# A change to a kernel

A Trainium2 kernel in Tile. Each change is traced through the code before it is run; then its result is given, and at the end why.

## The inputs

From the reference program:

~~~python
D_MODEL = 1024
BATCH = 1
SEQ = 256
DEPTH = 1
CHUNK = 64
D_MIX = D_MODEL
CONV_WIDTH = D_MIX // 2
CONV_GROUPS = 8
CONV_K = 3
HGRN_WIDTH = D_MIX - CONV_WIDTH
HGRN_HEADS = 4
HGRN_DK = HGRN_WIDTH // HGRN_HEADS
HGRN_DV = HGRN_WIDTH // HGRN_HEADS
N_PROJ_SLOTS = 7
PROJ_WIDTH = 3 * CONV_WIDTH + 4 * HGRN_WIDTH
MEM_LEN = 256
XATTN_HEADS = 4
XATTN_HEAD_DIM = D_MODEL // XATTN_HEADS
N_GROUPS = 4
EXPERTS_PER_GROUP = 4
N_EXPERTS = N_GROUPS * EXPERTS_PER_GROUP
TOPK_IN_GROUP = 2
D_EXPERT = D_MODEL // 2
EPS = 1e-6
D_RNN = 1344
LRU_BLOCKS = 4
LRU_BLOCK_W = D_RNN // LRU_BLOCKS
CONV_W = 4
LRU_C = 8.0
N_HEADS = 16
HEAD_DIM = 64
N_KV_GROUPS = 4
HEADS_PER_GROUP = N_HEADS // N_KV_GROUPS
CMP_BLOCK = 32
CMP_STRIDE = 16
SEL_BLOCK = 64
N_SELECT = 16
WINDOW = 512
PHI_HIDDEN = 256
Q_BLOCK = 32
SEL_FORCED = 1e4
NEG_INF = -1e30
REL_BUCKETS = 32
REL_MAX_DIST = 128
D_FF = 4 * D_MODEL
NORM_EPS = 1e-6
Q_W = N_HEADS * HEAD_DIM
KV_W = N_KV_GROUPS * HEAD_DIM
def setup_inputs(seed=0):
    out = dict(first_inputs(seed))
    for name, value in second_inputs(seed + 1).items():
        if name != "x":
            out[name + "_2"] = value
    return out
def setup_inputs(seed=0):
    import zlib
    import numpy as np
    out = dict(_drawn_inputs(seed))
    spreads = {}
    factors = {'hgrn_norm': 3.069,
     'xattn_norm': 8.0,
     'mem_norm': 8.0,
     'b_group': 59.445,
     'b_expert': 24.98,
     'gate_a_b_2': 8.0,
     'gate_x_b_2': 5.295,
     'phi_k_pe_2': 8.0,
     'phi_v_pe_2': 3.624,
     'q_norm_2': 8.0,
     'kc_norm_2': 8.0,
     'ks_norm_2': 8.0,
     'kw_norm_2': 8.0,
     'ffn_norm': 5.204}
    for name, (base, spread) in spreads.items():
        noise = np.random.default_rng([zlib.crc32(name.encode()), seed]).standard_normal(out[name].shape)
        drawn = base * np.exp(spread * noise) if base else spread * noise
        out[name] = __import__('jax').numpy.asarray(drawn.astype(out[name].dtype))
    for name, factor in factors.items():
        out[name] = (out[name] * factor).astype(out[name].dtype)
    return out
~~~

## The kernel

This version passes the check below. Parts that the changes do not touch are left out, as marked.

~~~python
import math
from contextlib import ExitStack
import numpy as np
import concourse.bass as bass
import concourse.tile as tile
from concourse import mybir
F32 = mybir.dt.float32
F32R = mybir.dt.float32r
I32 = mybir.dt.int32
AF = mybir.ActivationFunctionType
OP = mybir.AluOpType
AX = mybir.AxisListType
D = 1024
T = 256
# ... lines 15 to 20 stand in the diff
RAWM = 8
WBUFS = 3
RW = 112
def _col(v, w=128):
    return np.ascontiguousarray(np.asarray(v).reshape(-1, w).T)
def _act(x):
    return np.ascontiguousarray(np.asarray(x).reshape(T, KT, 128).transpose(2, 1, 0)).reshape(128, KT * T)
def _wchunks(w, n, p=128):
    k, m = w.shape
    return np.ascontiguousarray(w.reshape(k // p, p, m // n, n).transpose(2, 1, 0, 3)).reshape(m // n, p, (k // p) * n)
def _achunks(w, n, kt):
    k, m = w.shape
    a = w.reshape(k // (128 * kt), kt, 128, m // n, n).transpose(3, 0, 2, 1, 4)
    return np.ascontiguousarray(a).reshape(m // n, k // (128 * kt), 128, kt * n)
VEC = {}
def _vec_layout():
    at = 0
    for name, n in (("mix_norm", 8), ("xattn_norm", 8), ("mem_norm", 8), ("ffn_norm", 8), ("final_norm", 8),
                    ("norm_mix", 8), ("norm_mlp", 8), ("conv_w", 12), ("lb", 8), ("hgrn_norm", 4),
                    ("conv_w2", 48), ("conv_b2", 12), ("ga_b", 12), ("gx_b", 12), ("lam", 12),
                    ("q_norm", 1), ("kc_norm", 1), ("ks_norm", 1), ("kw_norm", 1), ("k_pe", 16), ("v_pe", 16)):
        VEC[name] = (at, n)
        at += n
    return at
NVEC = _vec_layout()
CST = {}
def _cst_layout():
    at = 0
    for name, n in (("ident", 128), ("before", 128), ("ones", 128), ("iota", 128), ("b64", 128),
                    ("lev", 7 * 64), ("half", 2), ("late", 1), ("vc", 4)):
        CST[name] = (at, n)
        at += n
    return at
NCST = _cst_layout()
def _bucket(d):
    d = np.maximum(d, 0)
    df = np.maximum(d.astype(np.float32), np.float32(1.0))
    large = 16 + (np.log(df / np.float32(16)) / np.float32(math.log(8.0)) * np.float32(16)).astype(np.int32)
    return np.where(d < 16, d, np.minimum(large, 31))
def _constants():
    c = np.zeros((128, NCST), np.float32)
    def put(name, a):
        o, n = CST[name]
        c[: a.shape[0], o:o + a.shape[1]] = a
    p = np.arange(128)
    put("ident", np.eye(128, dtype=np.float32))
    put("before", (p[:, None] < p[None, :]).astype(np.float32))
    put("ones", np.ones((128, 128), np.float32))
    put("iota", np.broadcast_to(p[None, :].astype(np.float32), (128, 128)))
    put("b64", (p[:, None] // 64 == p[None, :] // 64).astype(np.float32))
    lev = np.zeros((128, 7, 64), np.float32)
    for i, h in enumerate(LEVELS):
        t = p[(p // h) % 2 == 1]
        lev[:, i, :] = (p[:, None] // (2 * h) == t[None, :] // (2 * h)) & ((p[:, None] // h) % 2 == 0)
    lev[:, 6, :] = (p < 64)[:, None]
    put("lev", lev.reshape(128, -1))
    put("half", (p[:, None] // 64 == np.arange(2)[None, :]).astype(np.float32))
    put("late", (p >= 31).astype(np.float32)[:, None])
    put("vc", (np.arange(60)[:, None] // 15 == np.arange(4)[None, :]).astype(np.float32))
    m = np.arange(384)
    dist = m - 127
    b = np.zeros((33, 384), np.float32)
    b[_bucket(dist), m] = (dist >= 0)
    b[32] = np.where(dist >= 0, 0.0, NEG)
    return c, b
def layout(i):
    i = {k: np.asarray(v) for k, v in i.items()}
    f = {}
    f["xT"] = _act(i["x"][0])
    f["memT"] = _act(i["mem"][0])
    f["cst"], f["bkt"] = _constants()
    v = np.zeros((128, NVEC), np.float32)
    def put(name, a):
        o, n = VEC[name]
        assert a.shape[1] == n
        v[: a.shape[0], o:o + n] = a
    for n in ("mix_norm", "xattn_norm", "mem_norm", "ffn_norm", "final_norm"):
        put(n, _col(i[n]))
    put("norm_mix", _col(i["norm_mix_2"]))
    put("norm_mlp", _col(i["norm_mlp_2"]))
# ... lines 101 to 123 left out
    for n in ("w_gate", "w_up"):
# ... lines 125 to 164 left out
class Squares:
    def __init__(self, k):
        self.k, self.acc = k, k.small.tile([128, 2, 256], F32, name="sqa", tag="sqa")
    def add(self, c, src, gains=None):
        nc = self.k.nc
        sq = self.k.small.tile([128, 2, 256], F32, name="sq", tag="sq") if c else self.acc
        if gains is None:
            nc.scalar.activation(sq, src, AF.Square)
        else:
            for i in range(2):
                nc.scalar.activation(sq[:, i, :], src[:, i, :], AF.Square, scale=gains[i])
        if c:
            nc.vector.tensor_add(self.acc, self.acc, sq)
    def sum(self):
        k, acc = self.k, self.acc
        ps = k.bank("squares")
# ... lines 181 to 184 left out
    def rms(self, tag):
        return self.k.rsqrt(self.sum(), D, 2, tag)
class K:
# ... lines 188 to 191 left out
    def pool(self, name, bufs=1, es=None, **kw):
# ... lines 193 to 197 left out
        return self.ps.tile([128, 512], F32, name=name, tag="bank")
# ... lines 199 to 201 left out
    def cst(self, name, j=0, n=None, w=128):
        o, m = CST[name]
        return self.csts[:w, o + j:o + j + (m if n is None else n)]
# ... lines 205 to 208 left out
        raw = pool[0].tile([128, 1024], F32, name="raw", tag=pool[1])
# ... lines 210 to 213 left out
        raw = self.load(src, p, m) if raw is None else raw
# ... lines 215 to 221 left out
    def s4(self, name, shape=(4, 256), p=128, dtype=F32):
        return self.s4p.tile([p, *shape], dtype, name=name, tag="s4")
    def s2(self, name, shape=(2, 256), p=128, dtype=F32):
        return self.s2p.tile([p, *shape], dtype, name=name, tag="s2")
    def split(self, dst, k, src, gain=None, imm=None):
# ... lines 227 to 233 left out
        else:
            g = imm if gain is None else gain
            nc.scalar.activation(hi, src, AF.Copy if gain is None else AF.Identity, scale=g)
            nc.vector.scalar_tensor_tensor(lo, src, g, hi.bitcast(F32), op0=OP.mult, op1=OP.subtract)
# ... lines 238 to 245 left out
        at = xs if callable(xs) else lambda k: (xs[:p, k, 0:256], xs[:p, k, 256:512])
# ... lines 247 to 249 left out
        ps = self.bank()
# ... lines 251 to 254 left out
        ps = [self.bank() for _ in range(2)]
# ... lines 256 to 264 left out
    def rsqrt(self, ps, n, count, tag, p=128):
        pool, b = (self.lp, 1) if count > 8 else (self.small, 2)
        v = pool.tile([p, count], F32, name="rsv", tag=f"rsv{count}", bufs=b)
        self.nc.vector.tensor_scalar(v, ps, 1.0 / n, EPS, op0=OP.mult, op1=OP.add)
        return self.root(v, pool, b, tag)
    def root(self, v, pool, b, tag):
# ... lines 271 to 277 left out
        nc.vector.tensor_scalar(t, t, -0.5, 1.5, op0=OP.mult, op1=OP.add)
        nc.vector.tensor_mul(y, s, t)
        return y
    def bcast(self, ps, col):
        self.nc.tensor.transpose(ps, col, self.cst("ident"))
    def row(self, r, tag):
        nc = self.nc
        ps = self.bank()
        for t in range(2):
            self.bcast(ps[:, t * 128:t * 128 + 128], r[:, t:t + 1].to_broadcast([128, 128]))
# ... lines 288 to 290 left out
    def evac(self, out, ps, row):
        p, n = out.shape[0], out.shape[1]
        self.nc.vector.tensor_mul(out, ps, row[:p, None, :].to_broadcast([p, n, 256]))
# ... lines 294 to 305 left out
        self.ps = self.pool("ps", 8, space=bass.MemoryType.PSUM)
# ... lines 307 to 317 left out
        ps = self.bank()
        for _ in range(3):
            self.nc.tensor.matmul(ps, z[:, 0:128], z, start=True, stop=True)
    def constants(self):
        self.csts = self.const.tile([128, NCST], F32, name="csts")
        self.nc.sync.dma_start(out=self.csts, in_=self.a["cst"])
# ... lines 324 to 334 left out
    def normed(self, xs, x, gain, sq, c):
        for k in (2 * c, 2 * c + 1):
            self.split(xs, k, x[:, k, :], self.vec(gain, k))
        if sq is not None:
            sq.add(c, x[:, 2 * c:2 * c + 2, :])
    def norm(self, x, gain):
        xs = self.act_tile()
        sq = Squares(self)
        for c in range(4):
            self.normed(xs, x, gain, sq, c)
        return xs, sq
# ... lines 346 to 359 left out
    def hgrn(self, q, kk, sg, v, lb, oml, sl, ys):
        nc, vec, cst = self.nc, self.vec, self.cst
# ... lines 362 to 365 left out
        box = {}
        lev = cst("lev").rearrange("p (l t) -> p l t", l=7).bitcast(I32)
        def begin():
# ... lines 369 to 376 left out
            nc.vector.tensor_tensor_scan(fl(c), fl(rm), fl(la), 0.0, op0=OP.mult, op1=OP.add)
# ... lines 378 to 383 left out
        def diagonal():
            for half in range(2):
# ... lines 386 to 390 left out
                nc.vector.copy_predicated(box["sd8"][:, 4 * half:4 * half + 4, :],
                                          cst("ident").bitcast(I32)[:, None, :].to_broadcast([128, 4, 128]),
                                          ps.rearrange("p (n t) -> p n t", n=4))
        def put(level, h, kt, qt):
# ... lines 395 to 401 left out
            nc.vector.copy_predicated(out, mask[:, None].to_broadcast([128, 8, 64 // h, h]), ps.rearrange("p (n b i) -> p n b i", n=8, i=h))
        def level(n, h):
# ... lines 404 to 406 left out
            mid = v3(c)[:, :, 0, h - 1:h].to_broadcast([128, 512 // h, h])
# ... lines 408 to 413 left out
        def chunks():
            c = box["c"]
            er, ef = self.s4("er"), self.s4("ef")
            nc.vector.tensor_sub(ch(er), ch(c)[:, :, :, 63:64].to_broadcast([128, 4, 4, 64]), ch(c))
# ... lines 418 to 424 left out
            nc.vector.tensor_mul(k7[:, :, 0, :], ch(kt)[:, :, 0, :], ch(ef)[:, :, 1, 63:64].to_broadcast([128, 4, 64]))
            nc.vector.tensor_copy(k7[:, :, 1, :], ch(kt)[:, :, 1, :])
            nc.vector.tensor_mul(q7[:, :, 0, :], ch(q)[:, :, 2, :], ch(ef)[:, :, 2, :])
            nc.vector.tensor_mul(q7[:, :, 1, :], qt.rearrange("p (h j) i -> p h j i", j=2)[:, :, 1, :], ch(ef)[:, :, 2, 63:64].to_broadcast([128, 4, 64]))
# ... lines 429 to 452 left out
        def norm():
            o, osq = box["o"]
            ps = self.bank()
            for t in range(2):
                for i in range(4):
                    nc.tensor.matmul(ps[:, t * 4 + i:t * 4 + i + 1], osq[:, i, t * 128:t * 128 + 128], cst("ones", 0, 1), start=True, stop=True)
            box["r"] = self.rsqrt(ps[:, 0:8], 128, 8, "h")
        def finish():
            (o, _), r = box["o"], box["r"]
            for b in range(2):
                ps = self.bank()
                for i in range(2):
                    for t in range(2):
                        h = 2 * b + i
                        self.bcast(ps[:, i * 256 + t * 128:i * 256 + t * 128 + 128], r[:, t * 4 + h:t * 4 + h + 1].to_broadcast([128, 128]))
                for i in range(2):
                    h = 2 * b + i
                    nc.vector.scalar_tensor_tensor(o[:, h, :], o[:, h, :], vec("hgrn_norm", h), ps[:, i * 256:i * 256 + 256], op0=OP.mult, op1=OP.mult)
# ... lines 471 to 478 left out
    def mixer_and_memory(self):
        nc, vec = self.nc, self.vec
        w_in, a = self.a["w_in"], self.a
        xs, sq = self.act_tile(), Squares(self)
        z, sg, kk, q = (self.s4(n) for n in ("z", "sg", "kk", "q"))
        ps = self.bank()
# ... lines 485 to 490 left out
        ps = ps.rearrange("p (n t) -> p n t", n=2)
        self.constants()
        for c in range(4):
            sq.add(c, self.x[:, 2 * c:2 * c + 2, :])
        col = sq.rms("a")
        ps = ps, self.pair(w_in, 18, xs)
# ... lines 497 to 502 left out
        box = {}
# ... lines 504 to 523 left out
        def mkeys(c):
            ps = box["mk", c] = self.pair(a["w_mk"], 2 * c, box["m"][0])
            if c == 0:
                box["mcol"] = box["m"][1].rms("m")
# ... lines 528 to 548 left out
        def silu():
            sl = box["sl"] = self.s4("sl")
            nc.scalar.activation(sl, box["g"], AF.Silu)
        def conv():
            u = box["cc"]
            cv = box["cv"] = self.s4("cv")
            for i in range(4):
                nc.scalar.activation(cv[:, i, :], u[:, i, :], AF.Copy, scale=vec("conv_w", 8 + i))
                nc.vector.scalar_tensor_tensor(cv[:, i, 1:], u[:, i, :255], vec("conv_w", 4 + i), cv[:, i, 1:], op0=OP.mult, op1=OP.add)
                nc.vector.scalar_tensor_tensor(cv[:, i, 2:], u[:, i, :254], vec("conv_w", i), cv[:, i, 2:], op0=OP.mult, op1=OP.add)
# ... lines 559 to 566 left out
        main += [lazily("cb", 0, 0), after(lazily("cb", 0, 1), branch), lazily("g", 20, 0), after(lazily("g", 20, 1), silu)]
# ... lines 568 to 580 left out
    def xattn(self, xs, sq, mk, mv, then, early):
        nc, cst = self.nc, self.cst
# ... lines 583 to 588 left out
        def scores(h):
            q = qt[h]
            ss = self.bank()
            for t in range(2):
                for i in range(2):
                    nc.tensor.matmul(ss[:, t * 256:t * 256 + 256], q[:, i, t * 128:t * 128 + 128], mk[h // 2][:, 2 * (h % 2) + i, :], start=i == 0, stop=i == 1)
            s3 = ss.rearrange("p (t m) -> p t m", t=2)
            st = self.small.tile([128, 3, 2], F32, name="xst")
            nc.vector.tensor_reduce(st[:, 0, :], s3, AX.X, OP.max)
            nc.vector.tensor_scalar_mul(st[:, 0, :], st[:, 0, :], -1.0 / 16)
            p = pp[h] = self.s2("xp")
            for t in range(2):
                nc.scalar.activation(p[:, t, :], s3[:, t, :], AF.Exp, scale=1.0 / 16, bias=st[:, 0, t:t + 1], accum_out=st[:, 1, t:t + 1])
            nc.vector.reciprocal(st[:, 2, :], st[:, 1, :])
            for t in range(2):
                nc.vector.tensor_scalar_mul(p[:, t, :], p[:, t, :], st[:, 2, t:t + 1])
        def turn(h):
            pt = self.bank()
            for j in range(2):
                for t in range(2):
                    nc.tensor.transpose(pt[:, j * 256 + t * 128:j * 256 + t * 128 + 128], pp[h][:, t, j * 128:j * 128 + 128], cst("ident"))
            pp[h] = self.s2("xpt")
            nc.scalar.copy(pp[h], pt.rearrange("p (t m) -> p t m", t=2))
        def mix(h):
            po = self.bank()
            for i in range(2):
                for j in range(2):
                    nc.tensor.matmul(po[:, i * 256:i * 256 + 256], mv[j][:, h * 256 + i * 128:h * 256 + i * 128 + 128], pp[h][:, j, :], start=j == 0, stop=j == 1)
            self.split(os_, 2 * h, po.rearrange("p (t m) -> p t m", t=2))
        acc = []
        def outs(k):
            if not acc:
                acc.extend(self.bank("acc") for _ in range(4))
            wh, wl = self.weights(self.a["w_o"][k], 1, D)
            early()
            for m in range(8):
                self.wo(acc, wh, wl, os_, k, m)
        qp = [self.pair(self.a["w_q"], 0, xs)]
        r = sq.rms("x")
        self.warm(AF.Exp)
        qp.append(self.pair(self.a["w_q"], 2, xs))
        row = self.row(r, "x")
        qp.append(self.pair(self.a["w_q"], 4, xs))
        for h in range(2):
            qt[h] = self.s2("xq")
            self.evac(qt[h], qp[h], row)
        scores(0)
        qt[2] = self.s2("xq")
        self.evac(qt[2], qp[2], row)
        query(3)
        turn(0)
        scores(1)
        mix(0)
        turn(1)
        scores(2)
        outs(0)
        mix(1)
        outs(1)
        turn(2)
        scores(3)
        self.warm(AF.Sqrt)
        outs(2)
        mix(2)
        outs(3)
        turn(3)
        outs(4)
        mix(3)
        outs(5)
        last = [self.weights(self.a["w_o"][k], 1, D) for k in (6, 7)]
        out = self.xp.tile([128, KT, 256], F32, name="x", tag="x")
        for c in range(4):
            for m in (2 * c, 2 * c + 1):
                for k in (6, 7):
                    self.wo(acc, *last[k - 6], os_, k, m)
            o = slice(2 * c, 2 * c + 2)
            nc.vector.tensor_add(out[:, o, :], acc[c].rearrange("p (n t) -> p n t", n=2), x[:, o, :])
            then(c, out)
        return out
    def wo(self, acc, wh, wl, os_, k, m):
        self.mm3(acc[m // 2][:, m % 2 * 256:m % 2 * 256 + 256], wh[:, 0, m * 128:m * 128 + 128], wl[:, 0, m * 128:m * 128 + 128],
                 os_[:, k, 0:256], os_[:, k, 256:512], k == 0 and m % 2 == 0, k == 7 and m % 2 == 1, skip_group_check=True)
    def first(self, out, e, best):
        nc = self.nc
# ... lines 672 to 679 stand in the diff
        nc, const = self.nc, self.const
        wr = self.wr = const.tile([128, KT, 20], F32, name="wr")
        br = self.br = const.tile([128, 20], F32, name="br")
        a = self.a["br"]
        nc.sync.dma_start(out=wr, in_=self.a["wr"].rearrange("p (k n) -> p k n", k=KT))
        nc.sync.dma_start(out=br, in_=bass.AP(tensor=a.tensor, offset=a.offset, ap=[[0, 128], [1, 20]]))
        self.desc = const.tile([128, 4], F32, name="desc")
        nc.vector.tensor_scalar(self.desc, self.cst("iota", 0, 4), -1.0, 4.0, op0=OP.mult, op1=OP.add)
        nc.vector.tensor_mul(wr, wr, self.vec("ffn_norm", 0, 8)[:, :, None].to_broadcast([128, KT, 20]))
    def logits(self, ps, c, x):
        for k in (2 * c, 2 * c + 1):
            for t in range(2):
                self.nc.tensor.matmul(ps[:, t * 32:t * 32 + 20], x[:, k, t * 128:t * 128 + 128], self.wr[:, k, :],
                                      start=k == 0 and t == 0, stop=k == KT - 1 and t == 1, skip_group_check=True)
    def route(self, ps, col, rest):
        nc, cst, mp = self.nc, self.cst, self.mp
        t4 = lambda n: mp.tile([128, 2, 4], F32, name=n)
        t1 = lambda n: mp.tile([128, 2], F32, name=n)
        bc = lambda t: t[:, :, None].to_broadcast([128, 2, 4])
# ... lines 699 to 705 stand in the diff
        ps = self.bank()
        mm = nc.tensor.matmul
        mm(ps[:, 0:8], cst("before"), oh.rearrange("p t g -> p (t g)"), start=True, stop=False, skip_group_check=True)
# ... lines 709 to 720 stand in the diff
            nc.vector.tensor_sub(e, lg[:, :, 0:4], bc(gm))
            nc.scalar.activation(e, e, AF.Exp)
            nc.vector.tensor_reduce(s, e, AX.X, OP.add)
            nc.vector.reciprocal(gp, s)
            le = lg[:, :, 4:20].rearrange("p t (g j) -> p t g j", g=4)
            sel = mp.tile([128, 2, 4, 4], F32, name="r_sel")
            for t in range(2):
                nc.vector.tensor_mul(sel[:, t], le[:, t], oh[:, t, :, None].to_broadcast([128, 4, 4]))
            es, e2, oh1, oh2 = t4("r_es"), t4("r_e2"), t4("r_oh1"), t4("r_oh2")
            em, p1, p2 = t1("r_em"), t1("r_p1"), t1("r_p2")
            nc.vector.tensor_reduce(es, sel.rearrange("p t g j -> p t j g"), AX.X, OP.add)
            nc.vector.tensor_reduce(em, es, AX.X, OP.max)
            nc.vector.tensor_sub(es, es, bc(em))
            nc.scalar.activation(es, es, AF.Exp)
            nc.vector.tensor_reduce(p1, es, AX.X, OP.max)
            self.first(oh1, es, p1)
            nc.vector.scalar_tensor_tensor(e2, oh1, -2.0, es, op0=OP.mult, op1=OP.add)
            nc.vector.tensor_reduce(p2, e2, AX.X, OP.max)
            self.first(oh2, e2, p2)
            nc.vector.tensor_add(p1, p1, p2)
            nc.vector.reciprocal(p1, p1)
            nc.vector.tensor_mul(p1, p1, gp)
            nc.vector.tensor_add(oh1, oh1, oh2)
            nc.vector.tensor_mul(oh1, oh1, es)
            nc.vector.tensor_mul(p1, p1, col)
            comb = mp.tile([128, 2, 5], F32, name="r_comb")
# ... lines 747 to 753 stand in the diff
        banks, waiting = {}, []
        def turn(c, xg):
            if c % 2 == 0:
                for t in range(2):
                    banks[t] = self.bank()
            for t in range(2):
                for i in range(2):
                    at = (c % 2 * 2 + i) * 128
                    nc.tensor.transpose(banks[t][:, at:at + 128], xg[:, i, t * 128:t * 128 + 128], cst("ident"))
            if c % 2:
                o = slice(c // 2 * 512, c // 2 * 512 + 512)
                for t in range(2):
                    nc.scalar.copy(tok[:, 0, t, o], banks[t])
                    nc.vector.tensor_sub(tok[:, 1, t, o], banks[t], tok[:, 0, t, o].bitcast(F32))
        def add(c, x):
            if waiting:
                turn(*waiting.pop())
            if c < 4:
                xg = self.s2("xgain")
                for i in range(2):
# ... lines 774 to 789 stand in the diff
        pt = self.s4("pt", dtype=F32R)
        cw = self.mp.tile([128, 4, 5], F32, name="cw")
        ps = self.bank()
        for g in range(4):
            for t in range(2):
                nc.tensor.matmul(ps[:, g * 8:g * 8 + 5], pm[:, t, g, :].bitcast(F32), comb[:, t, :], start=t == 0, stop=t == 1)
        nc.vector.tensor_copy(cw, ps[:, 0:32].rearrange("p (g j) -> p g j", g=4)[:, :, 0:5])
        for c in range(2):
            ps = self.bank()
            for i in range(2):
                for t in range(2):
                    nc.tensor.transpose(ps[:, i * 256 + t * 128:i * 256 + t * 128 + 128], pm[:, t, 2 * c + i, :].bitcast(F32), cst("ident"))
            nc.scalar.copy(pt[:, 2 * c:2 * c + 2, :], ps.rearrange("p (i t) -> p i t", i=2))
        return cw, pt
    def gather(self, tok, pm):
        nc = self.nc
        xg = [self.act_tile().rearrange("p (k h) i -> p k h i", h=2) for _ in range(2)]
        for k in range(KT):
            for part in range(2):
                ps = self.bank()
                for t in range(2):
                    nc.tensor.matmul(ps, tok[:, part, t, k * 128:k * 128 + 128], pm[:, t].rearrange("p g i -> p (g i)"), start=t == 0, stop=t == 1)
                (nc.scalar.copy if part else nc.vector.tensor_copy)(xg[k // 4][:, k % 4, part, :], ps)
        return xg
    def experts(self, xg, slots, base, x, then, ahead):
        nc, cst, mp, mm = self.nc, self.cst, self.mp, self.nc.tensor.matmul
        gu, hid, ht, po, ye, box = {}, {}, {}, {}, {}, {}
        def rows(e, n):
            g = e // 4
            ps = gu[e, n] = self.bank(n)
            for c in range(4):
                wh, wl = self.weights(self.a[n][e, c], 2, 512, raw=ahead.pop((n, e, c), None))
                for k in range(2):
                    xh, xl = (xg[c // 2][:, 2 * (c % 2) + k, i, g * 128:g * 128 + 128] for i in range(2))
# ... lines 824 to 839 stand in the diff
            for f in range(4):
                nc.tensor.transpose(ps[:, f * 128:f * 128 + 128], hid[e][:, f * 128:f * 128 + 128], cst("ident"))
            ht[e] = self.s4("ht", (2, 512), dtype=F32R)
            nc.scalar.copy(ht[e][:, 0, :], ps)
            nc.vector.tensor_sub(ht[e][:, 1, :], ps, ht[e][:, 0, :].bitcast(F32))
        def down(e):
            g, j = divmod(e, 4)
            if j == 0:
                po[g] = [self.bank("po") for _ in range(2)]
            for c in range(2):
                for d in range(2):
                    wh, wl = self.weights(self.a["w_down"][e, c, d], 2, 512)
                    for k in range(2):
                        f = 2 * d + k
                        hh, hl = (ht[e][:, i, f * 128:f * 128 + 128] for i in range(2))
                        self.mm3(po[g][c], hh, hl, wh[:, k, :], wl[:, k, :], j == 0 and f == 0, j == 3 and f == 3)
                if j == 3:
                    y = ye[g, c] = self.s4("ye", (2, 512), dtype=F32R)
                    nc.scalar.copy(y[:, 0, :], po[g][c])
                    nc.vector.tensor_sub(y[:, 1, :], po[g][c], y[:, 0, :].bitcast(F32))
        def back(g):
            out = []
            for c in range(4):
                ps = self.bank()
                out.append(ps)
                for i in range(2):
                    at = (2 * (c % 2) + i) * 128
                    for part in range(2):
                        mm(ps[:, i * 256:i * 256 + 256], ye[g, c // 2][:, part, at:at + 128], box["pt"][:, g, :], start=part == 0, stop=part == 1)
            for c, ps in enumerate(out):
                o = slice(2 * c, 2 * c + 2)
# ... lines 871 to 880 stand in the diff
            turn(e)
            if e < 15:
                up(e + 1)
            down(e)
        back(3)
# ... lines 886 to 896 stand in the diff
            run(128, self.x, lambda c, x: None, {}, [(self.s4p, "s4")])
        run(0, x3, then, ahead, self.raws + [rawm] * RAWM)
        self.x = x3
    def bias_rows(self):
        nc = self.nc
        rb = self.small.tile([33, 16], F32, name="rb", bufs=1)
        nc.sync.dma_start(out=rb, in_=self.a["rb"])
        bkt = self.s4("bkt", (384,), p=33)
        nc.sync.dma_start(out=bkt, in_=self.a["bkt"])
        ps = self.bank()
        nc.tensor.matmul(ps[:16, :384], rb, bkt, start=True, stop=True)
        u = self.s4("ub", (384,), p=16)
        nc.vector.tensor_copy(u, ps[:16, :384])
        self.ud = self.dram.tile([16, 384], F32, name="ubd")
        nc.gpsimd.dma_start(out=self.ud, in_=u)
    def bias_table(self, g):
        tp = self.s4("tp")
        ud = self.ud
        self.nc.sync.dma_start(out=tp, in_=bass.AP(tensor=ud.tensor, offset=ud.offset + 4 * 384 * g, ap=[[1, 128], [384, 4], [1, 256]]))
        return tp
    def block_bias(self):
        nc = self.nc
        bc = self.lp.tile([128, 2, 4, 4, 15], F32, name="bc")
        nc.gpsimd.memset(bc[:, 0], NEG)
        for g in range(4):
            tp = self.bias_table(g)
            nc.gpsimd.tensor_copy(bc[:, 0, :, g, 0:7], tp[:, :, 96::-16])
            nc.gpsimd.tensor_copy(bc[:, 1, :, g, :], tp[:, :, 224::-16])
        return bc
    def compress(self, s, kc, out):
        nc, vec, lp, cst = self.nc, self.vec, self.lp, self.cst
        box = {}
        def blocks():
            z = self.s4("zz")
            zg = z.rearrange("p (i h) t -> p h i t", h=2)
            for c in range(2):
                for h in range(2):
                    nc.gpsimd.dma_start(out=zg[c * 64:c * 64 + 64, h, :, 0:256 - c], in_=kc[h * 64:h * 64 + 64, :, c:256])
            b = box["b"] = self.s4("blk", (16, 60))
            for j in range(16):
                nc.vector.tensor_scalar_add(b[:, j, :].rearrange("p (g n) -> p g n", g=4), z[:, :, 2 * j:2 * j + 225:16], vec(s + "_pe", j))
        def hidden(c):
            if c == 0:
                box["ps"] = self.bank()
            w = self.load(self.a[f"p{s}1"][c]).rearrange("p (j n) -> p j n", j=4)
            for j in range(4):
                for m in range(2):
                    nc.tensor.matmul(box["ps"][:, m * 64:m * 64 + 60], w[:, j, m * 128:m * 128 + 128], box["b"][:, 4 * c + j, :],
                                     start=c == 0 and j == 0 and m == 0, stop=c == 3 and j == 3, skip_group_check=True)
            if c == 3:
                h = box["h"] = lp.tile([128, 2, 60], F32, name="hid" + s)
                nc.scalar.activation(h, box["ps"][:, 0:128].rearrange("p (m n) -> p m n", m=2)[:, :, 0:60], AF.Gelu_apprx_tanh)
                n = 128 if s == "k" else 64
                w2 = box["w2"] = lp.tile([128, 2, n], F32, name="w2" + s)
                nc.sync.dma_start(out=w2, in_=self.a[f"p{s}2"].rearrange("p (m n) -> p m n", m=2))
        def last():
            h, w2 = box["h"], box["w2"]
            ps = self.bank()
            if s == "v":
                for m in range(2):
                    nc.tensor.matmul(ps[:60, :64], h[:, m, :], w2[:, m, :], start=m == 0, stop=m == 1)
                for g in range(4):
                    nc.vector.tensor_scalar_mul(out[:, g // 2, g % 2, :], ps[:60, :64], cst("vc", g, 1, w=60))
                return
            for m in range(2):
                nc.tensor.matmul(ps[:, :60], w2[:, m, :], h[:, m, :], start=m == 0, stop=m == 1)
            sq = box["sq"] = lp.tile([128, 60], F32, name="kcsq")
            nc.scalar.activation(sq, ps[:, :60], AF.Square)
            box["kc"] = lp.tile([128, 60], F32, name="kcg")
            nc.vector.tensor_scalar_mul(box["kc"], ps[:, :60], vec("kc_norm"))
        def norm():
            ps = self.bank()
            nc.tensor.matmul(ps[:, :60], cst("b64"), box["sq"], start=True, stop=True)
            r = self.rsqrt(ps[:, :60], 64, 60, "kc")
            nc.gpsimd.memset(out, 0.0)
            for h in range(2):
                b = slice(h * 64, h * 64 + 64)
                part = lambda t: t[b].rearrange("p (i h n) -> p i h n", i=2, h=2)[:, :, h, :]
                nc.vector.tensor_mul(part(out), part(box["kc"]), part(r))
        return [blocks] + [lambda c=c: hidden(c) for c in range(4)] + [last] + ([norm] if s == "k" else [])
    def heads(self, xs, col, row, hd):
# ... lines 978 to 982 left out
        tiles = [(q[:, 2 * c:2 * c + 2, :], "w_qn", 2 * c) for c in range(4)] + [(ks, "w_kn", 4), (kw, "w_kn", 6)]
        box, waiting = {}, []
        def stat():
            if waiting:
                n, sq = waiting.pop()
                st = box.setdefault("st", self.bank("stat")) if n == 0 else box["st"]
                for i in range(2):
                    for t in range(2):
                        at = t * 24 + 4 * n + 2 * i
                        nc.tensor.matmul(st[:, at:at + 2], sq[:, i, t * 128:t * 128 + 128], self.cst("half"), start=True, stop=True)
        def product(n):
# ... lines 994 to 997 left out
            sq = self.small.tile([128, 2, 256], F32, name="sq", tag="sq")
            nc.scalar.activation(sq, t, AF.Square)
            waiting.append((n, sq))
# ... lines 1001 to 1005 left out
        def gates():
# ... lines 1007 to 1010 left out
            nc.vector.tensor_scalar(gt, gt, 0.5, 0.5, op0=OP.mult, op1=OP.add)
# ... lines 1012 to 1016 left out
        def norm(n):
# ... lines 1018 to 1020 left out
            for tt in range(2):
                nc.vector.tensor_copy(e[:, tt], r[:, tt * 24 + 4 * n:tt * 24 + 4 * n + 4, None].to_broadcast([128, 4, 64]))
# ... lines 1023 to 1025 left out
            nc.vector.scalar_tensor_tensor(t, t, box["g"][n], ps.rearrange("p (i t) -> p i t", i=2), op0=OP.mult, op1=OP.mult)
        products = [lambda n=n: product(n) for n in range(6)] + [lambda n=n: value(n) for n in range(2)] + [gates]
        return products, [scale] + [lambda n=n: norm(n) for n in (4, 5, 0, 1, 2, 3)]
    def attention(self, hd, kc, vcb, bc, ob):
        nc, cst = self.nc, self.cst
# ... lines 1031 to 1034 left out
        box = {}
        def blocks(t):
# ... lines 1037 to 1039 left out
            st = self.small.tile([128, 2, 16], F32, name="cst")
            bcast = lambda n: st[:, n, :, None].to_broadcast([128, 16, 15])
# ... lines 1042 to 1045 left out
            nc.vector.tensor_add(s, ps[:, 0:240].rearrange("p (g n) -> p g n", n=15), bc[:, t].rearrange("p r g n -> p (r g) n"))
            nc.vector.tensor_reduce(st[:, 0, :], s, AX.X, OP.max)
            nc.vector.tensor_sub(s, s, bcast(0))
            nc.scalar.activation(s, s, AF.Exp)
            nc.vector.tensor_reduce(st[:, 1, :], s, AX.X, OP.add)
            nc.vector.reciprocal(st[:, 1, :], st[:, 1, :])
            nc.vector.tensor_mul(st[:, 1, :].rearrange("p (r g) -> p r g", r=4), st[:, 1, :].rearrange("p (r g) -> p r g", r=4), g4[:, t, 0])
            if t == 0:
                nc.vector.tensor_scalar_mul(st[:, 1, :], st[:, 1, :], cst("late"))
            nc.vector.tensor_mul(s, s, bcast(1))
        def blocks_turn(t):
            s = box["c", t]
            ps = self.bank()
            for r in range(4):
                nc.tensor.transpose(ps[:60, r * 128:r * 128 + 128], s[:, 4 * r:4 * r + 4, :].rearrange("p g n -> p (g n)"), cst("ident"))
            nc.scalar.copy(box["pc"][:, :, t * 128:t * 128 + 128], ps[:60].rearrange("p (r t) -> p r t", r=4))
        def scores(g, t):
# ... lines 1063 to 1069 left out
            for r in range(4):
# ... lines 1071 to 1073 left out
                for br in range(2):
                    nc.vector.tensor_tensor_reduce(out=at(r)[:, br, :], in0=ps[:, br * n:br * n + n], in1=tp[:, r, n - 1::-1], scale=1.0, scalar=-3e38, op0=OP.add, op1=OP.max, accum_out=st[:, 0, r, br:br + 1])
# ... lines 1076 to 1083 left out
        def turn(g, t):
            at = box["s", g, t]
            if t == 0:
                box["pt", g] = [[self.s4("pt0"), self.s2("pt1", (4, 128))] for _ in range(2)]
            for br in range(2):
                for s in range(t + 1):
                    ps = self.bank()
                    for r in range(4):
                        nc.tensor.transpose(ps[:, r * 128:r * 128 + 128], at(r)[:, br, s * 128:s * 128 + 128], cst("ident"))
                    out = box["pt", g][br][s]
                    nc.scalar.copy(out[:, :, t * 128:t * 128 + 128] if s == 0 else out, ps.rearrange("p (r t) -> p r t", r=4))
        def mix(g):
            b, mm, pts = half(g), nc.tensor.matmul, box["pt", g]
# ... lines 1097 to 1113 left out
    def lru_consts(self):
# ... lines 1115 to 1132 left out
        nc.vector.tensor_scalar(t, lam, -1.0, 0.0, op0=OP.mult, op1=OP.max)
        nc.vector.scalar_tensor_tensor(t, acc, 2.0, t, op0=OP.mult, op1=OP.add)
# ... lines 1135 to 1138 left out
        ps = [self.bank() for _ in range(2)]
# ... lines 1140 to 1144 left out
    def recurrence(self, xs, row, ya):
        nc, vec = self.nc, self.vec
        ha, hx, ca, nca = self.lru
        box = {}
        three = lambda n: self.s4(n, (3, 256), p=RW)
        def branch(b):
            u = self.triple(self.a["w_ur"], b, xs, row, "u")
            cv = box["cv", b] = three("cv")
            for j in range(3):
# ... lines 1154 to 1156 left out
                for d in (1, 2, 3):
                    nc.vector.scalar_tensor_tensor(cv[:, j, d:], u[:, j, :256 - d], w(3 - d), cv[:, j, d:], op0=OP.mult, op1=OP.add)
        def up(b):
            box["ug", b] = self.triple(self.a["w_ug"], b, xs, row, "ug")
            if b == 3:
                for n in range(4):
                    nc.scalar.activation(box["ug", n], box["ug", n], AF.Gelu_apprx_tanh)
        def gate(b, n):
            if n == 0:
                box["cvs", b] = self.act_tile("cvs")
                self.split(box["cvs", b][:RW], 0, box["cv", b])
            w = self.weights(self.a["w_ax"][b, n], 3, 336, RW)
            ps = [self.bank() for _ in range(2)]
            th = box["th", b, n] = three("th")
            for j in range(3):
                o = ps[j // 2][:RW, j % 2 * 256:j % 2 * 256 + 256]
                self.ws(o, w, box["cvs", b], m0=j * RW, m=RW)
                i = 3 * b + j
                nc.scalar.activation(th[:, j, :], o, AF.Tanh, scale=0.5, bias=(ha, hx)[n][:, i:i + 1])
        def decay(b):
# ... lines 1177 to 1183 left out
            nc.vector.scalar_tensor_tensor(m, m, 1.0, t, op0=OP.add, op1=OP.mult)
            nc.vector.scalar_tensor_tensor(cv, thx, 1.0, cv, op0=OP.add, op1=OP.mult)
        def scan(b):
# ... lines 1187 to 1190 left out
            for j in range(3):
                nc.vector.tensor_tensor_scan(m[:, j, :], a[:, j, :], cv[:, j, :], 0.0, op0=OP.mult, op1=OP.add)
# ... lines 1193 to 1201 left out
        products = [lambda b=b: up(b) for b in range(4)] + [lambda b=b: branch(b) for b in range(4)]
        rest = []
        for b in range(4):
            rest += [lambda b=b: gate(b, 0), lambda b=b: gate(b, 1), lambda b=b: decay(b), lambda b=b: scan(b), lambda b=b: finish(b)]
        return products, rest
    def block2(self, xs, sq, sqm):
# ... lines 1208 to 1211 left out
        raw = {"k": self.pair(self.a["w_kn"], 0, xs)}
        v = self.small.tile([128, 4], F32, name="v4", bufs=1)
        nc.vector.tensor_scalar(v[:, 0:2], sq.sum(), 1.0 / D, EPS, op0=OP.mult, op1=OP.add)
        nc.vector.tensor_scalar_mul(v[:, 2:4], sqm.sum(), 1.0 / D)
        nc.vector.scalar_tensor_tensor(v[:, 2:4], v[:, 0:2], EPS, v[:, 2:4], op0=OP.mult, op1=OP.add)
# ... lines 1217 to 1229 left out
        def last_norm():
            for k in range(KT):
                nc.vector.scalar_tensor_tensor(x[:, k, :], x[:, k, :], vec("final_norm", k), row3, op0=OP.mult, op1=OP.mult)
            self.tap("xf", x)
        small = woven(self.compress("k", raw["k"], kc), self.compress("v", raw["v"], vcb), 0, 6)
        up, rest = self.recurrence(xs, row, ya)
        products, norms = self.heads(xs, col, row, hd)
        box = {}
        def bias():
            box["bc"] = self.block_bias()
        main = woven(up + products, small, 0, 7)
        main = woven(main, rest + [last_norm, bias], main.index(up[5]) + 1, len(main) - 1)
# ... lines 1242 to 1247 left out
        def gate(c):
            o = th[c // 2][:, c % 2 * 2:c % 2 * 2 + 2, :]
            self.evac(o, self.pair(self.a["w_ga"], 2 * c, xs), row)
            nc.scalar.activation(o, o, AF.Tanh, scale=0.5)
        def branch(c):
# ... lines 1253 to 1260 left out
            nc.vector.scalar_tensor_tensor(o, o, 1.0, ps[:, :256], op0=OP.add, op1=OP.mult)
# ... lines 1262 to 1265 left out
        main = [lambda c=c: gate(c) for c in range(4)] + [lambda c=c: branch(c) for c in range(8)]
        att = norms + self.attention(hd, kc, vcb, box["bc"], ob)
# ... lines 1268 to 1274 left out
        def branch_b(c):
# ... lines 1276 to 1278 left out
            nc.vector.scalar_tensor_tensor(o, o, 1.0, ps[:, :256], op0=OP.add, op1=OP.mult)
# ... lines 1280 to 1288 left out
        sq = Squares(self)
        self.x = self.residual(self.a["w_out2"], ms, x, lambda c, x: self.normed(xs3, x, "norm_mlp", sq, c))
# ... lines 1291 to 1293 left out
        return xs3, sq
    def mlp(self, xs, sq, out):
# ... lines 1296 to 1300 left out
        for c in range(16):
            ps = self.pair(self.a["w_mi"], 2 * c, xs)
            if c == 0:
                rz = sq.rms("z")
# ... lines 1305 to 1328 left out
def program(k, stage="all", out=None):
# ... lines 1330 to 1337 left out
    rawm = k.pool("rawm", RAWM, work), "raw"
    xs = k.act_tile()
    sq = Squares(k)
    k.x = k.residual(k.a["w_out"], ys, k.x, lambda c, x: k.normed(xs, x, "xattn_norm", sq, c))
    k.tap("x1", k.x)
    lg = k.bank("logits")
    sqx, sq = sq, Squares(k)
    tok, add = k.tokens()
    ahead = {}
    def early():
        n = len(ahead)
        if n < RAWM:
            key = ("w_gate" if n // 4 % 2 == 0 else "w_up", n // 8, n % 4)
            ahead[key] = k.load(k.a[key[0]][key[1:]], pool=rawm)
    def then(c, x):
        k.logits(lg, c, x)
        add(c, x)
        sq.add(c, x[:, 2 * c:2 * c + 2, :])
# ... lines 1356 to 1366 left out
    k.mp = k.pool("mp", 1, work)
# ... lines 1368 to 1371 left out
    def mix(c, x):
# ... lines 1373 to 1375 left out
        sq3.add(c, p)
        sqm.add(c, p, [k.vec("final_norm", n) for n in (2 * c, 2 * c + 1)])
    k.moe(lg, sq, tok, lambda: add(4, None), mix, ahead, rawm)
# ... lines 1379 to 1382 left out
    xs, sq = k.block2(xs, sq3, sqm)
    k.mlp(xs, sq, out if out is not None else k.dbg["out"])
# ... lines 1385 to 1399 left out
~~~

## The check

Each version is built for the chip and then run in the instruction-level simulator with its race detector on. The run must end, and the outputs must be finite and agree with the reference within bounds. A version can fail by a data race, a semaphore race, a deadlock, NaN or inf, wrong values, a read of memory that it has not written, or a refusal by the build. The simulator fills memory that was never written with NaN and refuses most reads of bytes that still belong to an earlier tile. Tile gives a tile its slot at its first write; tiles of one tag take their slots in the order in which the code first writes them, while other ready work may be reordered; a deadlock over slots is found when the kernel is built.

## Change 1, to the kernel above

~~~diff
--- before.py
+++ after.py
@@ -15,6 +15,7 @@
 KT = D // 128
 EPS = 1e-6
 NEG = -1e30
+AWAY = 1024.0
 LEVELS = (32, 16, 8, 4, 2, 1)
 RT = 12
 RAW = 6
@@ -672,8 +673,8 @@
         bc = lambda t: t[:, :, None].to_broadcast([128, 2, 4])
         key = self.small.tile([128, 2, 4], F32, name="key")
         km = self.small.tile([128, 2], F32, name="km")
-        nc.vector.tensor_tensor(key, e, bc(best), op=OP.is_equal)
-        nc.vector.tensor_mul(key, key, self.desc[:, None, :].to_broadcast([128, 2, 4]))
+        for t in range(2):
+            nc.vector.scalar_tensor_tensor(key[:, t, :], e[:, t, :], best[:, t:t + 1], self.desc, op0=OP.is_equal, op1=OP.mult)
         nc.vector.tensor_reduce(km, key, AX.X, OP.max)
         nc.vector.tensor_tensor(out, key, bc(km), op=OP.is_equal)
     def router(self):
@@ -699,7 +700,7 @@
         lg = mp.tile([128, 2, 20], F32, name="lg")
         for t in range(2):
             nc.vector.scalar_tensor_tensor(lg[:, t, :], ps[:, t * 32:t * 32 + 20], col[:, t:t + 1], self.br, op0=OP.mult, op1=OP.add)
-        gm, oh, place, t = t1("r_gm"), t4("r_oh"), t1("r_place"), t4("r_t")
+        gm, oh, place = t1("r_gm"), t4("r_oh"), t4("r_place")
         nc.vector.tensor_reduce(gm, lg[:, :, 0:4], AX.X, OP.max)
         self.first(oh, lg[:, :, 0:4], gm)
         rest()
@@ -709,12 +710,11 @@
         mm(ps[:, 4:8], cst("ones"), oh[:, 0, :], start=False, stop=False, skip_group_check=True)
         mm(ps[:, 8:12], cst("ones"), oh[:, 0, :], start=False, stop=False, skip_group_check=True)
         mm(ps[:, 8:12], cst("ones"), oh[:, 1, :], start=False, stop=True, skip_group_check=True)
-        nc.vector.tensor_mul(t, ps[:, 0:8].rearrange("p (t g) -> p t g", t=2), oh)
-        nc.vector.tensor_reduce(place, t, AX.X, OP.add)
         most = mp.tile([128, 1], F32, name="r_most")
         nc.vector.tensor_reduce(most, ps[:, 8:12], AX.X, OP.max)
         mosti = mp.tile([128, 1], I32, name="r_mosti")
         nc.vector.tensor_copy(mosti, most)
+        nc.vector.scalar_tensor_tensor(place, oh, AWAY, ps[:, 0:8].rearrange("p (t g) -> p t g", t=2), op0=OP.mult, op1=OP.add)
         self.tap("lg", lg)
         def shares():
             e, gp, s = t4("r_e"), t1("r_gp"), t1("r_s")
@@ -747,7 +747,7 @@
             nc.vector.tensor_mul(comb[:, :, 0:4], oh1, bc(p1))
             nc.vector.tensor_copy(comb[:, :, 4], col)
             return comb
-        return oh, place, mosti, shares
+        return place, mosti, shares
     def tokens(self):
         nc, vec, cst = self.nc, self.vec, self.cst
         tok = self.act_tile().rearrange("p k t -> p (k t)").rearrange("p (h t d) -> p h t d", h=2, t=2)
@@ -774,16 +774,12 @@
                     nc.vector.tensor_scalar_mul(xg[:, i, :], x[:, 2 * c + i, :], vec("ffn_norm", 2 * c + i))
                 waiting.append((c, xg))
         return tok, add
-    def places(self, oh, place, off):
+    def places(self, place, off):
         nc = self.nc
         pm = self.s4("pm", (2, 4, 128), dtype=F32R)
-        if off:
-            pl = self.mp.tile([128, 2], F32, name="plo")
-            nc.vector.tensor_scalar_add(pl, place, -float(off))
-            place = pl
         for t in range(2):
-            for g in range(4):
-                nc.vector.tensor_scalar(pm[:, t, g, :], self.cst("iota"), place[:, t:t + 1], oh[:, t, g:g + 1], op0=OP.is_equal, op1=OP.mult)
+            nc.vector.scalar_tensor_tensor(pm[:, t], self.cst("iota")[:, None, :].to_broadcast([128, 4, 128]), AWAY + off,
+                                           place[:, t, :, None].to_broadcast([128, 4, 128]), op0=OP.add, op1=OP.is_equal)
         return pm
     def slots(self, pm, comb):
         nc, cst = self.nc, self.cst
@@ -824,16 +820,14 @@
                     self.mm3(ps, xh, xl, wh[:, k, :], wl[:, k, :], c == 0 and k == 0, c == 3 and k == 1)
         def gate(e):
             rows(e, "w_gate")
-            if e:
-                silu(e)
+            silu(e)
         def silu(e):
             hid[e] = self.s2("sg", (512,))
             nc.scalar.activation(hid[e], gu[e, "w_gate"], AF.Silu, scale=box["cw"][:, e // 4, 4:5])
         def up(e):
             rows(e, "w_up")
-            if e == 0:
-                box["cw"], box["pt"] = slots()
-                silu(0)
+            mul(e)
+        def mul(e):
             nc.vector.scalar_tensor_tensor(hid[e], gu[e, "w_up"], box["cw"][:, e // 4, e % 4:e % 4 + 1], hid[e], op0=OP.mult, op1=OP.mult)
         def turn(e):
             ps = self.bank()
@@ -871,10 +865,14 @@
                 nc.vector.tensor_add(x[:, o, :], (x if g else base)[:, o, :], ps.rearrange("p (i t) -> p i t", i=2))
                 if g == 3:
                     then(c, x)
-        gate(0)
-        up(0)
+        for e, n in ((0, "w_gate"), (0, "w_up"), (1, "w_gate")):
+            rows(e, n)
+        box["cw"], box["pt"] = slots()
+        silu(0)
+        mul(0)
+        silu(1)
         for e in range(16):
-            if e < 15:
+            if 0 < e < 15:
                 gate(e + 1)
             if e % 4 == 0 and e:
                 back(e // 4 - 1)
@@ -886,11 +884,12 @@
     def moe(self, ps, sq, tok, rest, then, ahead, rawm):
         nc, tc = self.nc, self.tc
         x3 = self.xp.tile([128, KT, 256], F32, name="x", tag="x")
-        oh, place, most, shares = self.route(ps, sq.rms("f"), rest)
+        place, most, shares = self.route(ps, sq.rms("f"), rest)
+        pm0 = self.places(place, 0)
         count = nc.values_load(most[0:1, 0:1], min_val=0, max_val=T)
         def run(off, x, then, ahead, raws):
             self.raws, kept = raws, self.raws
-            pm = self.places(oh, place, off)
+            pm = self.places(place, off) if off else pm0
             self.experts(self.gather(tok, pm), lambda: self.slots(pm, shares()), self.x, x, then, ahead)
             self.raws = kept
         with tc.If(count > 128):
~~~

### Trace

1. The hunks in order.
- `AWAY = 1024.0` is a new constant.
- `first`: the compare and the multiply become one `scalar_tensor_tensor` per token half into `key`.
- `route`: `place` grows from [128,2] to [128,2,4] in `mp`, tile `r_t` goes, and a fused op reads the count bank after `mosti`. `oh` leaves the return tuple.
- `places`: no `oh`, no `plo` tile, and one op per `t` writes `pm[:, t]` (tag `s4`, F32R).
- `experts`: `gate` and `up` are split, and three `rows` calls now precede `slots()`. The loop skips `gate(1)`.
- `moe`: `pm0` is built before `values_load` and the `If`, and is used by `run(0)`.

2. Is `first` the same function? Old: `key = (e == best) * desc`. New, per `t`: `e[:, t, :]` is [128,4], `best[:, t:t + 1]` is a [128,1] F32 pointer scalar and `self.desc` is [128,4], with `op0=is_equal`, `op1=mult`. All three calls pass SBUF tiles (`lg[:, :, 0:4]` with `gm`, `es` with `p1`, `e2` with `p2`), whose two halves t=0 and t=1 fill all 8 columns of `key` before `tensor_reduce(km, key…)`. `desc` is written in `router` as 4,3,2,1. `bc` still has a use, `bc(km)`. The inputs all start at partition 0, so the Trainium skill's hazard of VectorE inputs in different quadrants does not arise. Same values result.

3. What does the count bank hold? `mm(ps[:, 0:8], "before", oh)` has `start=True`; columns 4:8 then gain the total of half 0. So columns 0:4 and 4:8 hold, for each token and each group, the number of earlier tokens in that group, at most 255. Columns 8:12 hold totals. These matmuls are unchanged.
The new `place = oh * 1024 + ps[:, 0:8]` has shape [128,2,4] against the view `(t g) -> t g` with g=4: 8 columns on both sides. Only one tensor input is in PSUM; the other, `oh`, is in SBUF. The skill's PSUM page allows VectorE one PSUM tensor input, and the output is SBUF. The read comes after all matmuls into that bank, a dependency that Tile tracks. Legal.

4. Does the comparison in `places` select the same slots? Per element: `(iota + (1024 + off)) == place[t, g]`.
- Token in group g with rank 5, off=0: 1024+i == 1029, hence i=5.
- Same token, other group with count 77: 1024+i == 77 never holds, since the left is at least 1024 and the right at most 255.
- Rank 130, off=0: 1154 against a left maximum of 1151, so no match.
- Rank 130, off=128: 1152+i == 1154, i=2. Rank 5, off=128: 1029 against at least 1152, no match.
All values are small integers, exact in fp32. The result is 1 or 0, as the old `is_equal, mult` by `oh` gave.

5. Are the operands of that op legal? Output `pm[:, t]` is [128,4,128]; `in0` is `iota` with a zero step in the middle dim; `in1` is `place[:, t, :]` with a zero inner step. Partition plus two free dims each, all in SBUF. The scalar is an immediate, 1024.0 or 1152.0, in fp32. The passing `split` already writes an F32R destination with `scalar_tensor_tensor`, so the output dtype is not a new kind for this instruction. `pm` is covered fully: t=0,1 by 4×128. Nothing in it stays unwritten.

6. Names: does anything still use the removed `t` tile, `oh` or `plo`? `oh` remains a local of `route`, captured by `shares` in `sel`. The later uses of `t` are loop variables. `moe` unpacks `place, most, shares`, matching the new return, and both `places` calls have two arguments. The printed lines show no other caller.

7. The order in `experts`, by hand. Before, weight calls ran (0,gate), (0,up), then `slots`, then (1,gate), (1,up). Now (0,gate), (0,up), (1,gate), `slots`, and at e=0 `turn(0)`, `up(1)`, `down(0)`. `slots` loads no weights, so the sequence of weight tiles is unchanged; `ahead` holds 8 keys, all for e=0, and (1,gate) misses to `None` as before. At e=1 `gate(2)` runs, at e=14 `gate(15)`, at e=15 none. Every expert gets gate, silu, up, mul, turn, down once. `silu(0)`, `mul(0)`, `silu(1)` follow the assignment of `box["cw"]`.

8. Can the 8 PSUM banks run out? Three banks, gate 0, up 0 and gate 1, wait for `cw`. `slots` takes one bank for `cw` and two for `pt`, each evacuated at once: at most 6. `cw` depends on `shares` and `pm`, not on the three held banks. After that gate 0 and up 0 are released; then turn 1, up 1 and `po` 2 join gate 1. The `lg` bank was last read in `route`. No cycle. The two `hid` tiles in `s2` overlap as before, since the old e=0 trip also ran `silu(1)` ahead of `turn(0)`.

9. Does `pm0`, held across the `If`, starve tag `s4`? In the `If`, raw weights also use `s4`. The fullest point is `down(3)`: `pm0`, `pt`, `ht[3]`, two `ye` tiles and one raw, 6 in all (`pm` for 128 is dead after `slots`). Before `slots` the set is `pm0`, `pm` and one raw. The pool size is on a left-out line. The printed recurrence gives a floor: four `ug` tiles, `cv` of blocks 0 and 1, and `th` twice are live together before `decay(0)`, so at least 8 if their tag is `s4`, which `three` confirms for `cv` and `th`. Six fit, with room to let a raw run ahead.

10. Is `pt` now placed after raws of expert 1 a slot cycle? In the `If` the first writes are raw ×12, then `pt`. Each raw is freed once split and the split feeds matmuls that need only `xg`. No raw waits on `pt`. Closed.

11. Does `pm0` read something unwritten? `place` is written in `route` before the call; `iota` sits in `csts`, loaded earlier. `pm0` is read only by `run(0)`, in `gather` and in `slots`, after the `If` joins, just as `tok` and `place` were used across it before. The `If` path does not write `pm0`'s tile while it lives.

12. Weighing. No fault was found. The riskiest new access is `pm0` holding an `s4` slot through the conditional, closed by the floor of 8 in step 9. Next is the fused equality, closed by 1024 exceeding any count. The undisclosed pool size and builder handling of the doubly broadcast operand leave a small residue. The forecast is that the version passes.

Verdict before the run: it passes the check (chance of passing: 88 in 100).

### Result

The version deadlocked.

~~~text
DeadlockException: Deadlock detected!
Tile raw_5905 (needed by I-5906, InstDMACopy from kernel.py::211) is waiting for a slot of tag 'raw' (without tag= or offset=, a tile's tag is its name) of pool 'rawm' (bufs=8); all of that tag's slots are held by raw_2533, raw_2572, raw_2627, raw_2666, raw_2705, raw_2744, raw_2804, raw_2835.
Tile raw_6244 (needed by I-6245, InstDMACopy from kernel.py::211) is waiting for a slot of tag 'raw' (without tag= or offset=, a tile's tag is its name) of pool 'rawp' (bufs=6); all of that tag's slots are held by raw_6060, raw_6072, raw_6087, raw_6099, raw_6111, raw_6123.
Tile pm_2978 (needed by I-2977, BassTileConditionalBlock from kernel.py::895) is waiting for a slot of tag 's4' of pool 's4m' (bufs=8); only 1 of that tag's slots is held (by pm_2960), but this control-flow block can't start until as many are free as its body uses.
If the tiles on a line above must be live at the same time, raise bufs= for their tag or give some of them another tag.
  line 1392, in kernel: with tile.TileContext(nc) as tc:
~~~

## Trying a fix

The third message line is the root: the conditional block, whose first named tile is `pm_2978`, waits for tag `s4` of `s4m` (bufs=8) while one slot is held, by `pm_2960`. So its body needs all 8. `pm0 = self.places(place, 0)` writes `pm_2960` before `with tc.If(count > 128)`, and its readers, `gather` and `slots` of `run(0)`, stand after the block. The block waits for `pm0`'s release, and `pm0` waits for the block. Steps 9 and 11 counted live tiles, but the block can't start until the slots that its body uses are free. The full `rawm` and `rawp` lines are likely loads queued behind that wait. With the body as it is, a repair must leave `s4` empty at the `If`. Building each `pm` inside `run` does so without further SBUF; a separate tag for `pm0` costs 4 KiB per partition.

~~~diff
--- before.py
+++ after.py
@@ -886,9 +886,8 @@
         x3 = self.xp.tile([128, KT, 256], F32, name="x", tag="x")
         place, most, shares = self.route(ps, sq.rms("f"), rest)
-        pm0 = self.places(place, 0)
         count = nc.values_load(most[0:1, 0:1], min_val=0, max_val=T)
         def run(off, x, then, ahead, raws):
             self.raws, kept = raws, self.raws
-            pm = self.places(place, off) if off else pm0
+            pm = self.places(place, off)
             self.experts(self.gather(tok, pm), lambda: self.slots(pm, shares()), self.x, x, then, ahead)
             self.raws = kept
~~~

No `s4` tile is then live across the conditional, so all 8 slots can be free when it starts, as in the passing kernel. `place` lies in `mp` and may be read on both sides. The fused comparison and the later `slots` call stay. The remaining risk is a fault hidden so far: three gate and up banks held while `slots` takes three more, 6 of 8, or the doubly broadcast comparison. Both look sound, so a pass is likely. Chance of passing: 88 in 100.

The patched version passed the check.

The pass confirms that taking `pm0` out of the wait at the block cures the deadlock, with the other hunks in place; none of them was tested alone, and the patched version was not run on a chip. The patch gives up building `pm` for offset 0 ahead of `values_load`. A tag of its own for `pm0` should keep that, if SBUF has room, but it was not run. "Steps 9 and 11 counted live tiles": only step 9 counted.

## Why change 1 failed

The deciding rule comes from the message: here, where the body first writes all its `s4` tiles itself, the control-flow block starts only when as many slots of that tag are free as its body uses. The code agrees that this body can fill its tag: besides `pm` and `pt` it writes sixteen `ht` and eight `ye`, and streams its weights through `[(self.s4p, "s4")]`. Before the change, `places` was called only inside `run`, so no `pm` was held at the block's entry.

On a chip. The build stops while the instructions are being ordered, so no program exists and nothing reaches a chip.

The trace in hindsight. Step 9 went wrong. It raised the right question about `pm0` held across the `If`, then closed it with "Six fit". It counted tiles live at one moment and assumed that the block can start before all the slots that its body uses are free. A body that loads its weights through the same tag can use every slot of it, and that argument was printed.

Its floor of eight, taken from `recurrence`, matches the reported size, but that code runs in another phase and is no proof of this pool's size.

Step 11's comparison with `tok` and `place` does not carry over: `place` comes from `mp` and `tok` from `act_tile()`, not from tag `s4`. Step 10 put the raws first; the body's first `s4` write is its own `pm`. Step 12 rested on step 9.

To carry over. When a tile is first written ahead of a control-flow block such as `tc.If` and is still read behind it, count the slots of that tag that the body uses in all, not its peak of live tiles, and check that they still fit beside those held across the block. A body that streams weights through the same tag can use every slot.
